# A change to a kernel

A Trainium2 kernel in Tile. Each change is traced through the code before it is run; then its result is given, and at the end why.

## The inputs

From the reference program:

~~~python
D_MODEL = 1024
BATCH = 1
SEQ = 256
DEPTH = 2
N_META = 16
BLOCK = 128
META_PAD = BLOCK - N_META
HEAD_DIM = 64
ROPE_THETA = 10000.0
NORM_EPS = 1e-6
NEG_INF = -1e30
SWA_HEADS = D_MODEL // (2 * HEAD_DIM)
SWA_KV_HEADS = SWA_HEADS // 4
SWA_GROUP = SWA_HEADS // SWA_KV_HEADS
SWA_WINDOW = 128
SWA_WIDTH = SWA_HEADS * HEAD_DIM
SWA_KV_WIDTH = SWA_KV_HEADS * HEAD_DIM
CONV_CHANNELS = D_MODEL // 2
CONV_WIDTH = 31
CONV_LN_EPS = 1e-5
SB_HEADS = D_MODEL // HEAD_DIM
SB_WIDTH = SB_HEADS * HEAD_DIM
AB_SPLITS = (SWA_WIDTH, SWA_KV_WIDTH, SWA_KV_WIDTH, SWA_WIDTH, 2 * CONV_CHANNELS, CONV_CHANNELS)
AB_IN = sum(AB_SPLITS)
AB_MIX = SWA_WIDTH + CONV_CHANNELS
SB_SPLITS = (SB_WIDTH, SB_WIDTH, SB_WIDTH, SB_WIDTH)
SB_IN = sum(SB_SPLITS)
N_EVEN = (DEPTH + 1) // 2
N_ODD = DEPTH // 2
N_EVEN_2 = (DEPTH + 1) // 2
N_ODD_2 = DEPTH // 2
EPS = 1e-6
GM_GROUPS = 4
GM_CH = D_MODEL // 8
GM_WIDTH = GM_GROUPS * GM_CH
GM_CHUNK = 128
POOL_WINDOWS = (2, 4, 8, 16)
def setup_inputs(seed=0):
    out = dict(first_inputs(seed))
    for name, value in second_inputs(seed + 1).items():
        if name != "x":
            out[name + "_2"] = value
    return out
def setup_inputs(seed=0):
    import zlib
    import numpy as np
    out = dict(_drawn_inputs(seed))
    spreads = {}
    factors = {'ab_sinks': 7.86,
     'ab_conv_ln_b': 3.14,
     'ada_b_2': 3.335,
     'norm_mix_2': 8.0,
     'norm_ffn_2': 43.177,
     'ev_g_v_2': 42.52,
     'ev_b_s_2': 30.042,
     'ev_pool_scale_2': 21.957,
     'od_lam_q1_2': 64.0,
     'od_lam_k1_2': 64.0,
     'od_lam_q2_2': 200.0,
     'od_lam_k2_2': 8.0,
     'od_g_sub_2': 200.0,
     'final_norm_2': 22.788}
    for name, (base, spread) in spreads.items():
        noise = np.random.default_rng([zlib.crc32(name.encode()), seed]).standard_normal(out[name].shape)
        drawn = base * np.exp(spread * noise) if base else spread * noise
        out[name] = __import__('jax').numpy.asarray(drawn.astype(out[name].dtype))
    for name, factor in factors.items():
        out[name] = (out[name] * factor).astype(out[name].dtype)
    return out
~~~

## The kernel

This version passes the check below. Parts that the changes do not touch are left out, as marked.

~~~python
from contextlib import ExitStack
import math
import numpy as np
import concourse.bass as bass
import concourse.tile as tile
from concourse import _compat, mybir
from concourse._compat import with_exitstack
from concourse.act_sets import SETS as _ACT_SETS
def _quiet(*args, **kwargs):
    pass
for _mod in (_compat, bass):
    for _name in ("log", "logger"):
# ... lines 13 to 28 left out
D = 1024
NX = 256
NM = 16
T1 = NX + NM
KC = D // P
NEG = -1.0e30
def _consts():
# ... lines 36 to 62 left out
    mm = np.full((P, NM), NEG, f)
    mm[:NM] = swa[:NM, :NM]
    c["mM"] = mm
# ... lines 66 to 70 left out
    xq = np.arange(NX) + NM
    kc = r + NM + P
    mc = np.where((r[:, None] >= 112) & (kc[:, None] < xq[None, -16:]), 0.0, NEG)
    c["sb"] = np.concatenate([np.where(r[:, None] < xq[None, :], 0.0, NEG),
                              np.where(r[:, None] + P < xq[None, 112:], 0.0, NEG), mc, mc], axis=1)
    c["causal"] = np.where(r[None, :] <= r[:, None], 0.0, NEG)
    c["tril_sT"] = (r[:, None] <= r[None, :]).astype(f)
    t = np.arange(NX)
    c["icnt"] = np.broadcast_to(
        np.stack([1.0 / np.minimum(t[:16] + 1, w) for w in (2, 4, 8, 16)])[None], (P, 4, 16))
    out, off = [], {}
    n = 0
    for name, a in c.items():
        a = np.ascontiguousarray(a, dtype=f).reshape(P, -1)
        off[name] = (n, a.shape[1])
        n += a.shape[1]
# ... lines 87 to 92 stand in the diff
        self.tc = tc
        self.nc = tc.nc
        self.a = aps
        self.const_d = const
        self.bgs = []
        self.pend = []
        self.follow = []
        self.hooks = []
        self.steps = []
        self.bg1 = []
        self.ns1 = 0.0
        self.debt = [0.0, 0.0]
        self.n_uid = 0
        self.cur_set = None
        self.pool_share = 0.5
        self.psum = ctx.enter_context(tc.tile_pool(name="psum", bufs=1, space=PSUM))
# ... lines 109 to 113 left out
    SETS = {"Exp": "natural_log_exp_and_others", "Ln": "natural_log_exp_and_others",
            "Sigmoid": "sigmoid_and_others", "Silu": "silu_and_others", "Sin": "silu_and_others",
            "Gelu": "gelu_and_others", "Sqrt": "sqrt_and_others"}
    def table(self, func):
        name = self.SETS[func]
        if self.cur_set != name:
            self.cur_set = name
            i = [n.name for n in _ACT_SETS].index(name)
            self.nc.scalar.add_instruction(mybir.InstLoadActFuncSet(
                name=self.nc.get_next_instruction_name(), act_func_set_id=i, ins=[], outs=[]))
    def act(self, out, in_, func, **kw):
        if func in self.SETS:
            self.table(func)
        self.nc.scalar.activation(out=out, in_=in_, func=getattr(ACTF, func), **kw)
    def mark(self, name):
        _MARKS.append((name, int(self.nc.get_next_instruction_name().split("-")[1])))
    BANKS = {"aux": 2, "s": 2, "mm": 4}
# ... lines 131 to 135 left out
    def tick(self, ns):
        for i, (lane, n) in enumerate(((self.bgs, ns), (self.bg1, self.ns1))):
# ... lines 138 to 215 left out
    def w_spec(self, w, cols, kc=KC):
        out = []
        for m0 in cols:
            def dma(raw, m0=m0):
                self.nc.sync.dma_start(
                    raw[:, :kc * 256].rearrange("p (k m) -> p k m", k=kc),
                    w[:, m0:m0 + 256].rearrange("(k p) m -> p k m", p=P))
            out.append(("w", dma, kc // 4))
        return out
    def o_spec(self, w, order=range(KC)):
        out = []
        order = list(order)
        for m0 in range(0, w.shape[1], 512):
            for i in range(0, len(order), 4):
# ... lines 230 to 235 left out
                out.append(("w", dma, 2))
        return out
    def u_spec(self, u):
        out = []
        for r0 in range(0, u.shape[0], 256):
# ... lines 241 to 245 left out
            out.append(("u", dma, 2))
        return out
    def v_spec(self, v):
        out = []
        for r0 in range(0, v.shape[0], 256):
# ... lines 251 to 254 left out
            out.append(("v", dma, 2))
        return out
    def after_unit(self, ns):
        for todo in (self.follow, self.pend):
            if todo is self.follow:
                self.follow = later = []
            else:
                self.pend = []
            for f in todo:
                g = f()
                if g is not None:
                    later.append(g)
        if self.hooks:
            self.hooks.pop(0)()
        if self.steps:
            try:
                next(self.steps[0])
            except StopIteration:
                self.steps.pop(0)
        self.tick(ns)
# ... lines 275 to 281 stand in the diff
            ps = [self.bank(tags[e % len(tags)]) for _ in range(2)]
            nu = kc // 4
            for j in range(nu):
                hi, lo = self.take()
                pw = ((hi, hhi), (lo, hhi), (hi, hlo))
                if e == 0:
                    order = [(pas, mm, kk) for kk in range(4) for pas in range(3) for mm in range(2)]
                else:
                    order = [(pas, mm, kk) for pas in range(3) for mm in range(2) for kk in range(4)]
                n_of = [0, 0]
                for pas, mm, kk in order:
                    w, x = pw[pas]
                    o = kk * 256 + mm * P
                    n_of[mm] += 1
                    nc.tensor.matmul(ps[mm][:, :T], w[:, o:o + P], x[:, j * 4 + kk, :T],
                                     start=(j == 0 and n_of[mm] == 1),
# ... lines 298 to 304 stand in the diff
        order = list(order)
        for e in range(n):
            ps = [self.bank("mm") for _ in range(4)]
            nu = len(order) // 2
            for j in range(nu):
                if e == 0 and need is not None:
                    need(j)
                hi, lo = self.take()
                for mm in range(4):
                    for pas, (w, x) in enumerate(((hi, hhi), (hi, hlo), (lo, hhi))):
                        for kk in range(2):
                            o = kk * 512 + mm * P
                            nc.tensor.matmul(ps[mm][:, :T], w[:, o:o + P], x[:, order[j * 2 + kk], :T],
                                             start=(j == 0 and pas == 0 and kk == 0),
                                             stop=(j == nu - 1 and pas == 2 and kk == 1))
                    if j == nu - 1:
                        g = consume(4 * e + mm, ps[mm][:, :T])
                        if g is not None:
                            self.follow.append(g)
                self.after_unit(ns)
# ... lines 325 to 328 left out
    def rsqrt(self, r, ss, n, eps, pool, tag):
        nc = self.nc
        w = r.shape[-1]
        self.act(r, ss, "Ln", scale=1.0 / n, bias=self.eps[:r.shape[0], eps:eps + 1])
# ... lines 333 to 363 left out
    def pre_norm(self, l, i):
        g = self.per.tile([P, KC], F32, name=self.uid("gain"))
# ... lines 366 to 368 left out
        s = mod[:, :8].unsqueeze(2).to_broadcast([P, KC, 2])
# ... lines 370 to 376 left out
    def scale(self, x, gain):
# ... lines 378 to 382 left out
        def f(c):
            self.act(self.h[0][:, c, :n], x[:, c, :], "Identity", scale=gain[:, c:c + 1])
            if c:
                low(c - 1)
            if c == KC - 1:
                low(c)
        return f
    def stats(self, x, T, pool, r):
        nc = self.nc
        sq = [pool.tile([P, 4, T], F32, name=self.uid("sq"), tag=f"sq{i}", bufs=1) for i in range(2)]
        def squares():
            self.act(sq[0], x[:, :4, :], "Square")
            self.act(sq[1], x[:, 4:, :], "Square")
        def tree():
            nc.vector.tensor_add(sq[0], sq[0], sq[1])
            nc.vector.tensor_add(sq[0][:, :2, :], sq[0][:, :2, :], sq[0][:, 2:, :])
            nc.vector.tensor_add(sq[0][:, 0, :], sq[0][:, 0, :], sq[0][:, 1, :])
        def total():
# ... lines 401 to 407 stand in the diff
        sc = self.scratch
        xin = sc[:, 256:2304].rearrange("p (t d) -> p t d", t=2)
        mt = sc[:NM, 2304:3328]
        vr0, vr, ar, self.cwr = sc[:8, 3328:3456], sc[:85, :P], sc[:104, P:2 * P], sc[:124, 3456:3584]
        rows = [("ab_pre_norm", a["ab_pre_norm"][0], 8), ("ab_post_norm", a["ab_post_norm"][0], 8),
                ("sb_pre_norm", a["sb_pre_norm"][0], 8), ("sb_post_norm", a["sb_post_norm"][0], 8),
                ("norm_mix0", a["norm_mix_2"][0], 8), ("norm_mix1", a["norm_mix_2"][1], 8),
                ("norm_ffn0", a["norm_ffn_2"][0], 8), ("norm_ffn1", a["norm_ffn_2"][1], 8),
                ("final_norm", a["final_norm_2"], 8),
                ("conv_b", a["ab_conv_b"][0], 4), ("conv_ln_g", a["ab_conv_ln_g"][0], 4),
                ("conv_ln_b", a["ab_conv_ln_b"][0], 4), ("ev_g_v", a["ev_g_v_2"][0], 4),
                ("pool_scale", a["ev_pool_scale_2"][0], 4), ("g_sub", a["od_g_sub_2"][0], 1)]
        self.vec = per.tile([P, 93], F32, name="vec")
        self.adab = per.tile([P, 104], F32, name="adab")
        self.cact = per.tile([P, KC], F32, name="cact")
        self.mod = [per.tile([P, 48], F32, name=f"mod{l}") for l in range(2)]
        self.h = [per.tile([P, KC, T1], F32R, name=f"h{i}") for i in range(2)]
# ... lines 425 to 446 left out
        ps = self.bank("aux")
# ... lines 448 to 450 left out
        for c in range(KC):
            ps = self.bank("mm")
# ... lines 453 to 464 left out
        def vectors():
# ... lines 466 to 471 left out
            self.follow.append(out)
        self.vectors = vectors
    def ada(self, l, half, raw_at, acc_at, row, nbuf):
# ... lines 475 to 485 left out
        def total(p):
# ... lines 487 to 494 left out
        for n in range(12):
# ... lines 496 to 498 left out
            for k in range(4):
# ... lines 500 to 508 left out
                if k == 2 and k4 == 0 and p:
                    total(p - 1)
                yield 660.0
        yield 1320.0
        total(5)
# ... lines 514 to 517 left out
        ps = self.aux_ps()
# ... lines 519 to 539 left out
    def ab_specs(self):
# ... lines 541 to 543 left out
        return (self.w_spec(a["ab_w_in"][0], cols) + out[:1] + self.w_spec(a["ab_w_pw2"][0], [0, 256], kc=4) + out[1:])
    def post_in(self, y, acc, gain, T, pool):
        nc = self.nc
        last = {}
        def consume(m, ps):
            self.act(y[:, m, :], ps, "Identity", scale=gain[:, m:m + 1])
            sq = acc
            if m:
                sq = pool.tile([P, T], F32, name=self.uid("psq"), tag="psq", bufs=2)
            self.act(sq, ps, "Square")
            if m:
                if m > 1:
                    nc.vector.tensor_add(acc, acc, last[m - 1])
                last[m] = sq
            if m == KC - 1:
                nc.vector.tensor_add(acc, acc, sq)
        return consume
    def post_r(self, acc, T, pool):
        ps = self.bank("aux")
# ... lines 563 to 566 left out
    def ab_layer(self, pool):
        nc, a, T = self.nc, self.a, T1
# ... lines 569 to 584 left out
        ch = pool.tile([P, KC, T], F32R, name="cat_hi")
        cl = pool.tile([P, KC, T], F32R, name="cat_lo")
# ... lines 587 to 591 left out
        def conv_w():
# ... lines 593 to 598 left out
            self.follow.append(out)
        self.hooks += self.stats(self.xT, T, pool, r) + [conv_w]
# ... lines 601 to 632 left out
        def rope(ps, dst, last=None):
# ... lines 634 to 668 left out
        def consume(m, ps):
            if m < 4 or 10 <= m < 14:
                half, c = divmod(m % 10, 4)
                half, c, isa = m // 10, 2 * (m // 10) + m % 2, (m % 10) // 2
                if not isa:
                    nc.vector.tensor_mul(sg[:, c, :], ps, r)
                    self.act(sg[:, c, :], sg[:, c, :], "Sigmoid")
                    nc.gpsimd.tensor_mul(sg[:, c, :], sg[:, c, :], r)
                else:
                    nc.vector.tensor_mul(up[:, c, 30:], ps, sg[:, c, :])
                    if c == 3:
                        h = (K3 + 32) // 2
                        self.bg1.append(conv_pool(3, K3, (cv[:, 3, :], part[:, 1, :])))
                        self.bgs.append(taps((3, K3, h, part[:, 2, :]), (3, h, 31, part[:, 3, :])))
                    elif c == 2:
                        self.bgs.append(taps((2, 0, 16, cv[:, 2, :]), (2, 16, 31, part[:, 0, :])))
                    elif c == 1:
                        self.bgs.append(taps((0, 0, 31, cv[:, 0, :]), (1, 0, 31, cv[:, 1, :])))
                return
            if m == 4:
                return rope(ps, kr, keys)
            if m == 5:
                return vals(ps)
            if m < 10:
                if m == 9:
                    self.pool_share = 1.0
                return rope(ps, qr[:, m - 6, :], (lambda: self.steps.append(att())) if m == 9 else None)
            nc.vector.tensor_mul((ga if m < 18 else gb)[:, (m - 14) % 4, :], ps, r)
        qts = [(0, NM, NM, mM), (NM, P, NM + P, mA), (NM + P, P, T, mB)]
        kts = [(0, NM), (NM, P), (NM + P, P)]
        def att():
# ... lines 700 to 709 left out
            def scores(qi, hs):
                q0, nq, nk, mask = qts[qi]
                out = []
                for par in range(2):
# ... lines 714 to 719 left out
                    out.append((ps, mine))
# ... lines 721 to 795 left out
            late = []
            for step in plan:
                todo, late = late, []
                for f in todo:
                    f()
                for f, *args in step:
                    g = f(*args)
                    if g is not None:
                        late.append(g)
                yield
        def layer_norm(rest):
            sq = pool.tile([P, 4, T], F32, name="lnsq", tag="sq0")
            rl = pool.tile([P, T], F32, name="lnr")
            def total(x):
# ... lines 810 to 813 left out
            def mean():
# ... lines 815 to 818 left out
                ps = total(cv)
# ... lines 820 to 823 left out
            def var():
                ps = total(sq)
# ... lines 826 to 832 left out
                    self.split(zh[:, c, :], zl[:, c, :], z)
                self.act(gb, gb, "Silu")
            return [mean, var]
        def c_out(m, ps):
            t = pool.tile([P, T], F32, name=self.uid("co"), tag="ao", bufs=2)
            nc.vector.tensor_mul(t, ps, gb[:, m, :])
            self.split(ch[:, 4 + m, :], cl[:, 4 + m, :], t)
        def need(j):
            if j == 0:
                while self.steps or self.follow or self.pend:
                    self.after_unit(800.0)
                self.drain()
                self.hooks += layer_norm(None)
            if j == 2:
                self.flush()
                self.mark('ab_pw2')
# ... lines 849 to 855 stand in the diff
        sq = pool.tile([P, T], F32, name="absq", tag="vT")
        self.linear_o(2, (ch, cl), T, self.post_in(y, sq, self.v["ab_post_norm"], T, pool), need=need)
        self.mark('ab_post')
        r2 = self.post_r(sq, T, pool)
        nxt = self.scale(self.xT, self.v["sb_pre_norm"])
        for c in range(KC):
            t = pool.tile([P, T], F32, name=self.uid("pt"), tag="hn", bufs=3)
            nc.vector.tensor_mul(t, y[:, c, :], r2)
            nc.gpsimd.tensor_add(self.xT[:, c, :], self.xT[:, c, :], t)
            nxt(c)
    def sb_specs(self):
        a = self.a
        cols = ([2048 + 256 * e for e in range(4)] + [c for e in range(4) for c in (256 * e, 1024 + 256 * e)]
                + [3072 + 256 * e for e in range(4)])
        return self.w_spec(a["sb_w_in"][0], cols) + self.o_spec(a["sb_w_out"][0])
    def sb_layer(self, pool):
        nc, a, T = self.nc, self.a, T1
# ... lines 873 to 875 left out
        q = tl([P, KC, NX], "sbq")
        qC = tl([P, KC, 32], "sbqC")
        k = tl([P, KC, T], "sbk")
        vs = [tl([P, D], f"sbv{i}") for i in range(3)]
        go = tl([P, KC, NX], "sbgo")
        oh = pool.tile([P, KC, NX], F32R, name="sbo_hi")
        ol = pool.tile([P, KC, NX], F32R, name="sbo_lo")
# ... lines 883 to 885 left out
        self.hooks += self.stats(self.xT, T, pool, r)
# ... lines 887 to 892 left out
        def consume(m, ps):
            if m < 8:
                vt = pool.tile([P, T], F32, name=self.uid("vt"), tag="vt", bufs=2)
                nc.vector.tensor_mul(vt, ps, r)
                def turn():
                    tp = self.bank("aux")
                    for i, k0 in enumerate((0, P, NM + P)):
                        nc.tensor.transpose(tp[:, i * P:(i + 1) * P], vt[:, k0:k0 + P], self.ident)
                    def out():
                        for i in range(3):
                            if i == 1:
                                self.act(vs[i][:, m * P:(m + 1) * P], tp[:, i * P:(i + 1) * P], "Copy")
                            else:
                                nc.vector.tensor_copy(vs[i][:, m * P:(m + 1) * P], tp[:, i * P:(i + 1) * P])
                    return out
                return turn
            if m < 24:
                e, i = divmod(m - 8, 4)
                c = 2 * e + i % 2
                if i < 2:
                    nc.vector.scalar_tensor_tensor(out=q[:, c, :], in0=ps[:, NM:], scalar=0.125, in1=r[:, NM:],
                                                   op0=ALU.mult, op1=ALU.mult)
                    for j in range(2):
                        nc.vector.tensor_copy(qC[64 * j:64 * j + 64, c, 16 * j:16 * j + 16],
                                              q[64 * j:64 * j + 64, c, NX - 16:])
                else:
                    nc.vector.tensor_mul(k[:, c, :], ps, r)
                    if m == 11:
                        self.steps.append(self.sb_attention(pool, tri, mask, q, qC, k, vs, values))
            else:
                c = m - 24
                t = pool.tile([P, NX], F32, name=self.uid("g"), tag="g", bufs=2)
                nc.vector.tensor_mul(t, ps[:, NM:], r[:, NM:])
                if c in here:
                    self.act(t, t, "Silu")
                    gated(c, go[:, c, :], t)
                else:
                    self.act(go[:, c, :], t, "Silu")
                    here.add(c)
        def values(c, op):
            if c in here:
                gated(c, op, go[:, c, :])
            else:
# ... lines 936 to 942 stand in the diff
        self.mark('sb_out')
        self.nxt = self.enter(0, 0) if self.chain else None
        sq = tl([P, NX], "sbsq")
        self.linear_o(2, (oh, ol), NX, self.post_in(y, sq, self.v["sb_post_norm"], NX, pool), ns=1320)
        r2 = self.post_r(sq, NX, pool)
        for c in range(KC):
            t = pool.tile([P, NX], F32, name=self.uid("pt"), tag="pt", bufs=3)
            nc.vector.tensor_mul(t, y[:, c, :], r2)
            nc.gpsimd.tensor_add(self.x2[:, c, :], self.xT[:, c, NM:], t)
            if self.nxt is not None:
                self.nxt(c)
    def sb_attention(self, pool, tri, mask, q, qC, k, vs, values):
        nc = self.nc
        NA, NB = NX, 144
        NE = NA + NB
        zps, zt, es, sps, rps = {}, {}, {}, {}, {}
# ... lines 959 to 968 left out
        def z_out(hd):
# ... lines 970 to 975 left out
            self.act(e, e, "Ln", bias=self.ones[:, 0:1])
# ... lines 977 to 1028 left out
    def ev_layer(self, pool):
        nc, a, T = self.nc, self.a, NX
# ... lines 1031 to 1052 left out
        ch = pool.tile([P, KC, T], F32R, name="ycat_hi")
        cl = pool.tile([P, KC, T], F32R, name="ycat_lo")
        for t in (pz, *pp):
            nc.gpsimd.memset(t[:, :, :pad], 0.0)
        def ws_turn():
# ... lines 1058 to 1063 left out
            self.follow.append(out)
        def center():
# ... lines 1066 to 1071 left out
                self.act(sq, z, "Square", accum_out=var[:, n:n + 1])
        def norm_v():
            self.rsqrt(rv, var, 512, 0, pool, "v")
            for n in range(2):
                nc.vector.tensor_scalar(out=vz[:, n, :], in0=vz[:, n, :], scalar1=rv[:, n:n + 1], scalar2=None,
                                        op0=ALU.mult)
        def gates(g0):
            sp = self.bank("s")
            for g in (g0, g0 + 1):
                for n in range(2):
                    o = ((g - g0) * 2 + n) * P
                    nc.tensor.matmul(sp[:, o:o + P], vz[:, n, g * P:(g + 1) * P], wsT[:, g, :], start=True, stop=True)
            def out():
                for g in (g0, g0 + 1):
                    o = (g - g0) * 2 * P
                    nc.vector.scalar_tensor_tensor(
                        out=sv[:, g], in0=sp[:, o:o + 2 * P].rearrange("p (n t) -> p n t", n=2),
# ... lines 1089 to 1098 stand in the diff
            nc.vector.tensor_copy(b, ps[:, T:T + 1])
            t = pool.tile([P, T], F32, name=self.uid("sb"), tag="sb", bufs=4)
            nc.vector.tensor_mul(t, ps[:, :T], r)
            return t, b
        def pooled(g, t, b):
            z = pz[:, g, :]
            self.act(z[:, pad:], t, "Identity", bias=b)
            cur = z
            w = 2 << g
            for k in range(g + 1):
                oth = pp[k % 2][:, g % 2, :]
                nc.vector.tensor_add(oth[:, pad:], cur[:, pad:], cur[:, pad - (1 << k):pad + T - (1 << k)])
                cur = oth
            d = p0[:, g, :]
            nc.vector.scalar_tensor_tensor(out=d, in0=cur[:, pad:], scalar=1.0 / w, in1=z[:, pad:],
                                           op0=ALU.mult, op1=ALU.subtract)
            nc.vector.tensor_mul(d[:, :pad], cur[:, pad:2 * pad], icnt[:, g, :])
# ... lines 1116 to 1127 left out
        def consume(m, ps):
            t, b = scale_bias(ps)
            if 4 <= m < 8:
                return pooled(m - 4, t, b)
            self.act(t, t, "Gelu", bias=b)
            if m < 4:
                def turn():
                    tp = self.bank("aux")
                    for n in range(2):
                        nc.tensor.transpose(tp[:, n * P:(n + 1) * P], t[:, n * P:(n + 1) * P], self.ident)
                    def out():
                        nc.vector.tensor_copy(vz[:, :, m * P:(m + 1) * P],
                                              tp[:, :T].rearrange("p (n c) -> p n c", n=2))
                    return out
                return turn
            g = m - 8
# ... lines 1144 to 1150 stand in the diff
        self.linear_o(2, (ch, cl), T, self.residual(g1, nxt), self.EV_ORDER, ns=1320)
    def residual(self, g, nxt=None):
        def consume(m, ps):
            self.nc.vector.scalar_tensor_tensor(out=self.x2[:, m, :], in0=ps, scalar=g[:, m:m + 1],
                                                in1=self.x2[:, m, :], op0=ALU.mult, op1=ALU.add)
            if nxt is not None:
                nxt(m)
        return consume
    def od_specs(self):
        a = self.a
        cols = [c for e in range(4) for c in (256 * e, 1024 + 256 * e)] + [2048 + 256 * e for e in range(4)]
        return self.w_spec(a["od_w_in_2"][0], cols) + self.o_spec(a["od_w_out_2"][0])
    def angles(self, pool):
        nc = self.nc
        tl = lambda name, dt=F32: pool.tile([P, NX], dt, name=name, tag="ang_" + name, bufs=1)
        inv = self.cload(pool, "inv2")
# ... lines 1167 to 1170 left out
        def reduce():
            nc.vector.memset(hp, math.pi / 2)
            nc.vector.tensor_copy(ang, pi)
            nc.vector.tensor_scalar(out=ang, in0=ang, scalar1=inv, scalar2=None, op0=ALU.mult)
            magic = 12582912.0
            nc.vector.tensor_scalar(out=kf, in0=ang, scalar1=1.0 / (2 * math.pi), scalar2=magic,
                                    op0=ALU.mult, op1=ALU.add)
            nc.vector.tensor_scalar(out=kf, in0=kf, scalar1=magic, scalar2=None, op0=ALU.subtract)
            rest = 2 * math.pi
            for i in range(4):
                if i < 3:
                    q = 2.0 ** (math.floor(math.log2(rest)) - 7)
                    part = math.floor(rest / q) * q
                else:
                    part = float(np.float32(rest))
                rest -= part
                nc.vector.scalar_tensor_tensor(out=ang, in0=kf, scalar=-part, in1=ang, op0=ALU.mult, op1=ALU.add)
            lim = 3.1415925
            nc.vector.tensor_scalar(out=ang, in0=ang, scalar1=lim, scalar2=-lim, op0=ALU.min, op1=ALU.max)
        def table():
            self.act(sin, ang, "Sin")
            self.act(kf, ang, "Abs")
            self.act(cos, kf, "Sin", scale=-1.0, bias=hp)
        return cos, sin, reduce, table
    def od_layer(self, pool):
        nc, a, T = self.nc, self.a, NX
# ... lines 1197 to 1199 left out
        r = tl([P, T], "r")
        rot = self.cload(pool, "rot")
        causal = self.cload(pool, "causal")
        cos, sin, reduce, table = self.angles(pool)
        lv = tl([P, 4, 64], "lv")
        for i, n in enumerate(("q1", "k1", "q2", "k2")):
            nc.sync.dma_start(lv[:, i, :], a[f"od_lam_{n}_2"][0].partition_broadcast(P))
        lam = tl([P, 2], "lam")
        lm = tl([P, 2, 64], "lm")
        lv4 = lv.rearrange("p (m two) d -> p m two d", two=2)
        gs = tl([P, 1], "gs")
        def lambdas():
            nc.vector.tensor_mul(lm, lv4[:, :, 0, :], lv4[:, :, 1, :])
            nc.vector.tensor_reduce(out=lam, in_=lm, axis=AX.X, op=ALU.add)
            self.act(lam, lam, "Exp")
            nc.vector.tensor_sub(lam[:, 0:1], lam[:, 0:1], lam[:, 1:2])
# ... lines 1216 to 1223 stand in the diff
        oh = pool.tile([P, KC, T], F32R, name="odo_hi")
        ol = pool.tile([P, KC, T], F32R, name="odo_lo")
        def rope(dst, t, last):
            rp = self.bank("aux")
            nc.tensor.matmul(rp[:, :T], rot, t, start=True, stop=True)
            nc.gpsimd.tensor_mul(dst, t, cos)
            def out():
                t2 = pool.tile([P, T], F32, name=self.uid("rt"), tag="rt", bufs=2)
                nc.vector.tensor_mul(t2, rp[:, :T], sin)
                nc.gpsimd.tensor_add(dst, dst, t2)
                if last is not None:
                    self.bgs.append(att(last))
            return out
        def turn(c, t):
            tp = self.bank("aux")
            for n in range(2):
                nc.tensor.transpose(tp[:, n * P:(n + 1) * P], t[:, n * P:(n + 1) * P], self.ident)
            def out():
                nc.vector.tensor_copy(vv[:, :, c * P:(c + 1) * P], tp[:, :T].rearrange("p (n c) -> p n c", n=2))
                if c % 2:
                    self.bgs.append(values(c // 2))
            return out
        def consume(m, ps):
            b = pool.tile([P, 1], F32, name=self.uid("b"), tag="b", bufs=4)
            nc.vector.tensor_copy(b, ps[:, T:T + 1])
            t = pool.tile([P, T], F32, name=self.uid("sb"), tag="sb", bufs=4)
            nc.vector.tensor_mul(t, ps[:, :T], r)
            self.act(t, t, "Identity", bias=b)
            if m < 16:
                e, i = divmod(m, 4)
                c = 2 * e + i % 2
                return lambda: rope((q if i < 2 else k)[:, c, :], t, e if i == 3 else None)
            return lambda: turn(m - 16, t)
        aT = {}
        def att(e):
# ... lines 1259 to 1261 left out
            for qt in range(2):
                nk = P * (qt + 1)
                pss = []
                for mp in range(2):
# ... lines 1266 to 1270 left out
                    pss.append(ps[:, :2 * nk].rearrange("p (h k) -> p h k", h=2))
# ... lines 1272 to 1308 left out
        def values(e):
            op = self.bank("s")
            at = aT.pop(e)
            for qt in range(2):
                for i in range(2):
                    hd = 2 * e + i
                    for kt in range(qt + 1):
                        nc.tensor.matmul(op[:, (2 * qt + i) * P:(2 * qt + i + 1) * P], at[:, i, qt + kt, :],
                                         vv[:, kt, hd * P:(hd + 1) * P], start=(kt == 0), stop=(kt == qt))
# ... lines 1318 to 1333 left out
            yield 1300.0
            tp = self.bank("s")
            for i in range(2):
                for qt in range(2):
                    nc.tensor.transpose(tp[:, i * T + qt * P:i * T + (qt + 1) * P], o[:, 2 * qt + i, :], self.ident)
            yield 1300.0
            tv = tp.rearrange("p (h t) -> p h t", h=2)
            sl = slice(2 * e, 2 * e + 2)
            self.act(oh[:, sl, :], tv, "Identity", scale=gs)
            nc.vector.scalar_tensor_tensor(out=ol[:, sl, :], in0=tv, scalar=gs, in1=oh[:, sl, :].bitcast(F32),
                                           op0=ALU.mult, op1=ALU.subtract)
            done[0] = e + 1
        done = [0]
        def need(j):
            while done[0] <= j:
                if self.bgs:
                    self.debt[0] = 1.0
# ... lines 1351 to 1357 stand in the diff
    def peer_specs(self, l):
        a = self.a
        return (self.w_spec(a["peer_w_q_2"][l].rearrange("d h k -> d (h k)"), range(0, 2048, 256))
                + self.u_spec(a["peer_u_2"][l]) + self.v_spec(a["peer_v_2"][l]))
    def peer(self, l, after=None):
        nc, a, T = self.nc, self.a, NX
        tc = self.tc
        with ExitStack() as st:
            big = st.enter_context(tc.tile_pool(name=f"slots{l}", bufs=1))
            NA = 96
            slots = big.tile([P, NA * NX], F32, name=f"slots{l}")
            self.slots = slots
            def sc(o, n, dt=None):
                v = slots[:, o:o + n]
                return v if dt is None else v.bitcast(dt)
            gain, sh, g2 = self.norm
# ... lines 1374 to 1381 left out
            pu = st.enter_context(tc.tile_pool(name=f"pu{l}", bufs=1))
            def top16(jobs, ns):
                for x, m, ix in jobs:
                    nc.vector.max(out=m[:, 0:8], in_=x)
                yield ns
                for x, m, ix in jobs:
                    nc.vector.max_index(out=ix[:, 0:8], in_max=m[:, 0:8], in_values=x)
                yield ns
                for x, m, ix in jobs:
                    nc.vector.match_replace(out=x, in_to_replace=m[:, 0:8], in_values=x, imm_value=-3.0e38)
                yield ns
                for x, m, ix in jobs:
                    nc.vector.max(out=m[:, 8:16], in_=x)
                yield ns
                for x, m, ix in jobs:
                    nc.vector.max_index(out=ix[:, 8:16], in_max=m[:, 8:16], in_values=x)
                yield ns
# ... lines 1399 to 1402 left out
            with ExitStack() as s2:
# ... lines 1404 to 1414 left out
                def key_turn(g):
                    tp = self.bank("aux")
                    for i in range(4):
                        nc.tensor.transpose(tp[:, i * P:(i + 1) * P], keys[:, 4 * g + i, :], self.ident)
                    def out():
                        self.act(keysT[:, 4 * g:4 * g + 4, :], tp.rearrange("p (h n) -> p h n", h=4), "Copy")
                    self.follow.append(out)
                def h2_chunks(c0):
                    for c in range(c0, c0 + 2):
                        t = pool.tile([P, T], F32, name=self.uid("hn"), tag="hn", bufs=2)
                        nc.vector.scalar_tensor_tensor(out=t, in0=self.x2[:, c, :], scalar=gain[:, c:c + 1], in1=r,
                                                       op0=ALU.mult, op1=ALU.mult)
                        self.act(h2[:, c, :], t, "Identity", bias=sh[:, c:c + 1])
                    if c0 == 6:
                        nc.scalar.dma_start(self.dr_h[l].rearrange("(c p) t -> p c t", p=P), h2)
                def h2_back():
                    for i in range(4):
                        nc.scalar.dma_start(hp[32 * i:32 * i + 32], self.dr_h[l][256 * i:256 * i + 256]
                                            .rearrange("(b p) t -> p b t", p=32))
# ... lines 1434 to 1445 stand in the diff
                    nc.vector.tensor_copy(b, ps[:, T:T + 1])
                    qs = pool.tile([P, T], F32, name=self.uid("qs"), tag="qs", bufs=4)
                    nc.vector.tensor_mul(qs, ps[:, :T], r)
                    self.act(qs, qs, "Identity", bias=b)
                    def score():
                        for t in range(2):
                            if m % 4 == 0:
                                sps[t] = self.bank("s")
                            nc.tensor.matmul(sps[t][:, (m % 4) * P:(m % 4 + 1) * P], qs[:, t * P:(t + 1) * P],
                                             keysT[:, m, :], start=True, stop=True)
                        if m % 4 == 3:
                            return out
                    def out():
                        for t in range(2):
                            self.act(sco[t][m // 4].rearrange("p h n -> p (h n)"), sps[t], "Copy")
                        self.bgs.append(level1(m // 4))
                        if m == 15:
                            self.bgs.append(level2())
                    return score
# ... lines 1465 to 1544 left out
                todo = {"ab": 0, "mm": 0, "out": 0}
# ... lines 1546 to 1567 left out
                def gate_out(g):
# ... lines 1569 to 1571 left out
                    for buf, i0, i1 in ((slots, 0, NA), (slotb[0], NA, P)):
                        sl = buf.rearrange("p (i t) -> p t i", t=T)[:, 4 * g:4 * g + 4, :]
                        parts.append((sl, i0, min(max(n, i0), i1), i1))
# ... lines 1575 to 1581 left out
                def gates_out():
                    while todo["out"] * 2 + 2 <= todo["mm"]:
                        gate_out(todo["out"])
                        todo["out"] += 1
                def gates_mm():
                    while todo["mm"] < todo["ab"]:
                        gate_mm(todo["mm"])
                        todo["mm"] += 1
                def gates_ab(n):
                    while n > 0 and todo["ab"] < NH:
                        gate_ab(todo["ab"])
                        todo["ab"] += 1
                        n -= 1
                def gelu(i, ps):
                    n = state["g"]
                    sl = slot(i)
                    if n:
                        tmp = pu.tile([P, T], F32, name=self.uid("gtmp"), tag="gtmp", bufs=1)
                        self.act(tmp[:, :n], ps[:, :n], "Gelu")
                        nc.vector.tensor_mul(sl[:, :n], sl[:, :n], tmp[:, :n])
# ... lines 1602 to 1608 stand in the diff
                for i in range(P):
                    gates_out()
                    hi, lo = self.take()
                    ps = self.bank("mm")
                    for pas, (w, x) in enumerate(((hi, hh), (hi, hl), (lo, hh))):
                        for c in range(KC):
                            nc.tensor.matmul(ps[:, :T], w[:, c * P:(c + 1) * P], x[:, c, :],
                                             start=(pas == 0 and c == 0), stop=(pas == 2 and c == KC - 1))
                    gates_mm()
                    if self.pend or self.follow or self.hooks:
                        self.after_unit(0.0)
                        assert i < 8
                    elif not slotb:
                        pq.close()
                        bigb = st.enter_context(tc.tile_pool(name=f"slotsb{l}", bufs=1))
                        slotb.append(bigb.tile([P, (P - NA) * NX], F32, name=f"slotb{l}"))
# ... lines 1625 to 1647 left out
            with ExitStack() as s2:
                pool = pu
                outs = [self.bank("mm") for _ in range(4)]
# ... lines 1651 to 1655 left out
                if after is not None:
                    self.use_ps("aux")
                    self.bgs.append(after)
# ... lines 1659 to 1667 left out
                for i in range(P):
# ... lines 1669 to 1672 left out
                    order = [(pas, c) for pas in range(3) for c in range(KC)]
# ... lines 1674 to 1683 left out
                for c in range(KC):
                    self.residual(g2, nxt)(c, out(c))
    def final(self, pool, out):
        nc, T = self.nc, NX
        r = self.rstd(self.x2, KC, T, D, 0, pool)
        o = pool.tile([P, 2, D], F32, name="o")
        for c in range(KC):
# ... lines 1691 to 1700 left out
def _build(ctx, tc, aps, const, out, stage=99, dbg=None):
# ... lines 1702 to 1705 left out
    def phase(name):
        st = ExitStack()
        return st, st.enter_context(tc.tile_pool(name=name, bufs=1))
# ... lines 1709 to 1726 left out
    k.xT = p1.tile([P, KC, T1], F32, name="xT")
    k.setup()
    if stage in (1, 2, 99):
        st, pool = phase("ab")
        k.ab_layer(pool)
        st.close()
        if stage > 1:
            with ExitStack() as st:
                pool = st.enter_context(tc.tile_pool(name="sb", bufs=1))
                if stage == 99:
                    k.bgs.append(ada0)
# ... lines 1738 to 1742 left out
    if stage in (3, 4, 99):
        k.mark('ev')
        st, pool = phase("ev")
        if stage != 99:
            k.use_ps("aux")
            for _ in ada0:
                pass
        if not k.chain:
            nxt = k.enter(0, 0)
            for c in range(KC):
                nxt(c)
        k.ev_layer(pool)
        st.close()
# ... lines 1756 to 1758 left out
    if stage in (5, 99):
        k.mark('od')
        st, pool = phase("od")
        if stage == 5:
            k.use_ps("aux")
            for _ in k.ada_pool(1):
                pass
        if not k.chain:
            nxt = k.enter(1, 0)
            for c in range(KC):
                nxt(c)
        k.od_layer(pool)
        st.close()
    if stage == 99:
        k.peer(1)
        k.mark('fin')
        st, pool = phase("fin")
        k.final(pool, out)
        st.close()
# ... lines 1778 to 1797 left out
~~~

## The check

Each version is built for the chip and then run in the instruction-level simulator with its race detector on. The run must end, and the outputs must be finite and agree with the reference within bounds. A version can fail by a data race, a semaphore race, a deadlock, NaN or inf, wrong values, a read of memory that it has not written, or a refusal by the build. The simulator fills memory that was never written with NaN and refuses most reads of bytes that still belong to an earlier tile. Tile gives a tile its slot at its first write; tiles of one tag take their slots in the order in which the code first writes them, while other ready work may be reordered; a deadlock over slots is found when the kernel is built.

## Change 1, to the kernel above

~~~diff
--- before.py
+++ after.py
@@ -87,6 +87,8 @@
         out.append(a)
     return np.ascontiguousarray(np.concatenate(out, axis=1)), off
 _CONST, _COFF = _consts()
+def nothing():
+    pass
 class _Kernel:
     def __init__(self, ctx, tc, aps, const):
         self.ctx = ctx
@@ -275,7 +277,7 @@
     def flush(self):
         while self.pend or self.follow or self.hooks:
             self.after_unit(0)
-    def linear(self, n, h, T, consume, kc=KC, ns=1600, tags=("mm",)):
+    def linear(self, n, h, T, consume, kc=KC, ns=1600, tags=("mm",), late=False):
         nc = self.nc
         hhi, hlo = h
         for e in range(n):
@@ -298,7 +300,8 @@
                                      stop=(j == nu - 1 and n_of[mm] == 12))
                 self.after_unit(ns)
             for mm in range(2):
-                self.pend.append(lambda m=2 * e + mm, t=ps[mm]: consume(m, t[:, :T]))
+                f = lambda m=2 * e + mm, t=ps[mm]: consume(m, t[:, :T])
+                self.pend.append((lambda f=f: f) if late and e == 0 else f)
     def linear_o(self, n, h, T, consume, order=range(KC), ns=1600, need=None):
         nc = self.nc
         hhi, hlo = h
@@ -401,7 +404,11 @@
             ps = self.bank("aux")
             nc.tensor.matmul(ps[:, :T], self.ones, sq[0][:, 0, :], start=True, stop=True)
             self.rsqrt(r, ps[:, :T], D, 0, pool, "")
-        return [lambda: (squares(), tree()), total]
+        def first():
+            squares()
+            self.table("Ln")
+            tree()
+        return [first, nothing, total]
     def setup(self):
         nc, per, a = self.nc, self.per, self.a
         self.x2 = per.tile([P, KC, NX], F32, name="x2")
@@ -849,7 +856,7 @@
                 self.linear(2, (zh, zl), T, c_out, kc=4, tags=("aux", "s"))
                 self.flush()
         self.ns1 = 1300.0
-        self.linear(11, self.h, T, consume, ns=2500)
+        self.linear(11, self.h, T, consume, ns=2500, late=True)
         self.pool_share = 0.5
         self.mark('ab_out')
         y = sc[:, :KC * T].rearrange("p (c t) -> p c t", c=KC)
@@ -936,7 +943,7 @@
                 self.act(go[:, c, :], op, "Copy")
                 here.add(c)
         self.use_ps("s")
-        self.linear(16, h, T, consume, ns=1980)
+        self.linear(16, h, T, consume, ns=1980, late=True)
         while self.pend or self.follow or self.steps:
             self.after_unit(0.0)
         y = pool.tile([P, KC, NX], F32, name="sby", tag="sbq")
@@ -1089,10 +1096,8 @@
                         scalar=self.v["ev_g_v"][:, g:g + 1],
                         in1=bs[:, g, :].unsqueeze(1).to_broadcast([P, 2, P]), op0=ALU.mult, op1=ALU.add)
             self.follow.append(out)
-        def nothing():
-            pass
         st = self.stats(self.x2, T, pool, r)
-        self.hooks += [st[0], st[1], nothing, ws_turn, nothing, nothing, center, norm_v, nothing,
+        self.hooks += st + [ws_turn, nothing, nothing, center, norm_v, nothing,
                        lambda: gates(0), lambda: gates(2)]
         def scale_bias(ps):
             b = pool.tile([P, 1], F32, name=self.uid("b"), tag="b", bufs=4)
@@ -1144,7 +1149,7 @@
             nc.vector.tensor_mul(t, t, sv[:, g].rearrange("p n t -> p (n t)"))
             self.split(ch[:, g, :], cl[:, g, :], t)
         self.use_ps("s")
-        self.linear(6, h, T + 2, consume, ns=1320)
+        self.linear(6, h, T + 2, consume, ns=1320, late=True)
         self.mark('ev_out')
         assert not self.bgs
         nxt = self.enter(0, 1) if self.chain else None
@@ -1216,8 +1221,7 @@
             nc.vector.tensor_scalar(out=lam[:, 0:1], in0=lam[:, 0:1], scalar1=lam_init, scalar2=None, op0=ALU.add)
             nc.vector.tensor_scalar(out=gs, in0=self.v["g_sub"], scalar1=1.0 - lam_init, scalar2=None, op0=ALU.mult)
         st = self.stats(self.x2, T, pool, r)
-        self.hooks += [st[0], lambda: (table(), st[1]()), lambdas]
-        reduce()
+        self.hooks += st + [lambda: (reduce(), table()), lambdas]
         q = tl([P, KC, T], "odq")
         k = tl([P, KC, T], "odk")
         vv = tl([P, 2, D], "odv")
@@ -1351,7 +1355,7 @@
                     self.tick(0.0)
                 else:
                     self.after_unit(0.0)
-        self.linear(12, h, T + 2, consume, ns=2600)
+        self.linear(12, h, T + 2, consume, ns=2600, late=True)
         self.mark('od_out')
         nxt = self.enter(1, 1) if self.chain else None
         self.linear_o(2, (oh, ol), T, self.residual(g1, nxt), ns=2600, need=need)
@@ -1434,12 +1438,10 @@
                 def h2_split(c0):
                     for c in range(c0, c0 + 4):
                         self.split(hh[:, c, :], hl[:, c, :], hp[:, c, :])
-                def nothing():
-                    pass
                 st2 = self.stats(self.x2, T, pool, r)
                 kt = [lambda g=g: key_turn(g) for g in range(4)]
                 hc = [lambda c=c: h2_chunks(c) for c in (0, 2, 4, 6)]
-                self.hooks += [st2[0], lambda: (st2[1](), kt[0]()), hc[0], hc[1], kt[1], hc[2], hc[3], nothing, kt[2],
+                self.hooks += [st2[0], st2[1], lambda: (st2[2](), kt[0]()), hc[0], hc[1], kt[1], hc[2], hc[3], kt[2],
                                nothing, h2_back, nothing, kt[3], nothing, lambda: h2_split(0), lambda: h2_split(4)]
                 def consume(m, ps):
                     b = pool.tile([P, 1], F32, name=self.uid("b"), tag="b", bufs=4)
@@ -1602,7 +1604,7 @@
                     if n < T:
                         self.act(sl[:, n:], ps[:, n:T], "Gelu")
                     state["u"] = i + 1
-                self.linear(8, h, T + 2, consume, ns=2400)
+                self.linear(8, h, T + 2, consume, ns=2400, late=True)
                 prev = None
                 self.mark('U')
                 due = 0.0
~~~

### Trace

1. The hunks in order.
- `nothing` moves to module level.
- `linear` gains `late`; at `e == 0` the pend entry becomes `lambda f=f: f`. This touches `pend`, `follow` and the lifetime of the first two "mm" banks.
- `stats` returns `[first, nothing, total]`, so `r` is written one hook later; `first` adds `self.table("Ln")`.
- ab, sb: `late=True`.
- ev: hooks become `st + [ws_turn, ...]`; `late=True`.
- od: hooks become `st + [lambda: (reduce(), table()), lambdas]`; the early `reduce()` goes; this touches `ang`, `kf`, `hp`, `cos`, `sin`, `lam`, `gs`; `late=True`.
- peer: `st2[1]` inserted, the `nothing` after `hc[3]` removed; `late=True`.

2. The schedule. With `kc=8`, `nu = 2`, so group e calls `after_unit` twice: U(2e+1), U(2e+2). Each call runs the old `follow`, then `pend`, then one hook; returned functions go into the new `follow`. Hook n runs at Un if the hook list is empty on entry.
- Before: consume(0,1) at U3, their returns at U4.
- After: the wrapper runs at U3 and returns `f`; consume(0,1) runs at U4 from `follow`; their returns run at U5, ahead of consume(2,3) from `pend`.
- consume(2e, 2e+1) stays at U(2e+3) for e ≥ 1, returns at U(2e+4).
- The defaults `f=f`, `m=`, `t=` bind per trip, so m = 0 and 1 stay distinct.

3. Is `r` written before its first read? `total` is hook 3 and runs at the end of U3. `nc.vector.tensor_mul(t, ps[:, :T], r)` is first traced at U4. All five `linear` calls that follow a `stats` carry `late=True`. The pw2 call `self.linear(2, (zh, zl), T, c_out, kc=4, ...)` reads `gb`, not `r`. The write precedes the read.

4. Are the first banks overwritten before they are read? `BANKS` gives "mm" 4 slots. Group 0 takes two, group 1 the other two, and group 2 requests banks after U4, where consume(0,1) has been traced. The deferral fits. The body of `bank` is left out.

5. The added `self.table("Ln")`. Its ScalarE neighbours are two `Square` activations before it and, later, the `Ln` of `rsqrt`. It sets `cur_set`; any other set-bound `act` in between changes `cur_set`, and `act` then reloads through `if func in self.SETS: self.table(func)`. The load has `ins=[], outs=[]` and touches no tile.

6. od, `cos` and `sin`. The writers are `self.act(sin, ang, "Sin")` and `self.act(cos, kf, "Sin", scale=-1.0, bias=hp)` in `table`, now hook 4, at the end of U4. The readers are `nc.gpsimd.tensor_mul(dst, t, cos)` in `rope` and `tensor_mul(t2, rp[:, :T], sin)` in its `out`.
- Is `rope` traced before `table`? consume(0) at U4 only returns `lambda: rope(...)`; that runs at U5, and `out` at U6. So `table` at U4 comes first.
- `reduce()` precedes `table()` in the tuple, so `hp`, `ang` and `kf` are written before their reads.
- `lambdas` moves from U3 to U5. `att(0)` is queued by `out` for m = 3: consume U5, `rope` U6, `out` U7. `lam` and `gs` exist by then.

7. od, "aux" banks (2 slots). U3: `total`. U5: rope 0, rope 1. U6: `follow` holds out 0, out 1, rope 2, rope 3, since `follow` ran before `pend` at U5. Both reads are traced ahead of the next two `self.bank("aux")` calls. U7: out 2, out 3. Tags "sb" and "b" (bufs=4) hold t0..t3 at U5; t4 arrives at U7, after rope 0 read t0 at U5.

8. sb. `turn` follows the same pattern: turn 0,1 at U5; out 0,1 then turn 2,3 at U6. Tag "vt" has bufs=2: vt2 is written at U5 from `pend`, after turn 0 and turn 1 read vt0 and vt1 from `follow` in the same call. The slot is released by an instruction traced earlier, so no cycle forms. Last trip: the `while self.pend or self.follow or self.steps` loop is unchanged.

9. ev. Old list: `st[0], st[1], nothing, ws_turn, ...`; new: `first, nothing, total, ws_turn, ...`. `ws_turn` stays at 4, `center` at 7, `norm_v` 8, `gates` 10 and 11.
- `center` needs all of `vz`: out 0,1 at U6, turn 2,3 at U6, out 2,3 in `follow` at U7, before hook 7.
- "aux": `ws_turn` runs at U4 and appends its `out` after turn 0,1, so U5 runs turn 0, turn 1, then that `out`. If `ws_turn` held an "aux" bank, turn 1 would be the third allocation. turn 1 would then wait for the `out` that frees the bank; that `out` depends on the U4 transposes, which TensorE issues earlier. Which bank tag `ws_turn` takes is left out.

10. ab. Hooks are `first, nothing, total, conv_w`; `conv_w` moves from U3 to U4, and the `out` it appends from U4 to U5. Order m = 0,1 (`sg`) at U4, then m = 2,3 (`up`) at U5, keeps `sg` written before `tensor_mul(up[:, c, 30:], ps, sg[:, c, :])`.
- Do the taps read weights before they are written? `taps(...)` for c = 1 is queued by consume(3) at U5 from `pend`; the `out` of `conv_w` runs earlier in U5 from `follow`. The order holds with no margin.
- consume(0,1) return `None`, so no "aux" bank is taken at U5. The bodies of `conv_w` and `taps` are left out.

11. peer. The list keeps 16 entries for 16 units. New positions: `st2[2]` with `kt[0]` 3, `hc[0]` 4, `hc[1]` 5, `kt[1]` 6, `hc[2]` 7, `hc[3]` 8, `kt[2]` 9, `h2_back` 11, `kt[3]` 13.
- `h2_chunks` reads `r` at U4, after `total` at U3.
- `keysT[:, 0:4]`: `out` at U4; `score` for m = 0 at U5.
- `keysT[:, 4:8]`: `kt[1]` at U6, `out` in `follow` at U7; consume(4) at U7 returns `score`, which runs at U8.
- m = 8 scores at U12 (`out` at U10); m = 12 at U16 (`out` at U14).
- `sps[t]` is allocated at `m % 4 == 0`: score 0,1 at U5, score 2,3 at U6, `out` at U7, score 4 at U8. Two "s" banks suffice.
- Hook 3 takes both "aux" banks; `kt[1]` asks three units later.
- The `dr_h` store stays traced (U8) before `h2_back` (U11).

12. Weighing. No printed line shows a read traced before its write, a bank reused before its reader, or a new operand or allocation. The open points include the bank tag in `ws_turn` and the left-out bodies in ab. The riskiest moved access is `nc.gpsimd.tensor_mul(dst, t, cos)`; it is closed by `return lambda: rope(...)`, which defers it to U5, after `lambda: (reduce(), table())` at U4. The version is expected to pass.

Verdict before the run: it passes the check (chance of passing: 80 in 100).

### Result

The version passed the check.

## Why change 1 passed

A near version read memory that it had not written, or went out of bounds:

~~~text
RuntimeError: Attempt to read data for sbuf tensor cos_16482 (id: 1952) accessed memory that's potentially conflicting with
  - slots0_4800 (line 1372, 
~~~

From that version to this one:

~~~diff
--- before.py
+++ after.py
@@ -1222,5 +1222,5 @@
             nc.vector.tensor_scalar(out=gs, in0=self.v["g_sub"], scalar1=1.0 - lam_init, scalar2=None, op0=ALU.mult)
         st = self.stats(self.x2, T, pool, r)
-        self.hooks += st + [reduce, lambda: (table(), lambdas())]
+        self.hooks += st + [lambda: (reduce(), table()), lambdas]
         q = tl([P, KC, T], "odq")
         k = tl([P, KC, T], "odk")
~~~

The change delays `total` by one hook and defers the first group's `consume` by one unit, so every later hook must still be traced before the first read of what it writes. The rule comes from the code: `after_unit` runs `follow`, then `pend`, then one hook, so `follow` work of a unit is traced before that unit's hook.

A tight place is `od_layer`. consume(0) runs at unit 4 and only returns `lambda: rope(...)`. `rope` runs from `follow` at unit 5 and reads `cos` in `nc.gpsimd.tensor_mul(dst, t, cos)`. With `st + [lambda: (reduce(), table()), lambdas]`, `table` is hook 4, so `cos` is written at the end of unit 4, one unit ahead.

The near version has `st + [reduce, lambda: (table(), lambdas())]`, which makes `table` hook 5. `rope` is then traced in unit 5 before `self.act(cos, kf, "Sin", scale=-1.0, bias=hp)`. The message names the tensor, `cos_16482`, and the earlier owner of the bytes, `slots0_4800`, the `slots` tile of `peer`. It does not name the reader; likely it is that `tensor_mul`. Tile orders by traced access, so that read had no producer to wait on; on a chip it would likely take stale bytes for chunks m = 0 and 1 (not run).

The trace in hindsight. The forecast was right. Step 6 decided it: `table` at U4, `rope` at U5, which is the one-unit margin that the near version loses. Step 3 closed the same question for `r`. Step 2 rested on an empty hook list at entry, step 4 on the left-out body of `bank`, step 9 on the left-out bank tag of `ws_turn`, and step 10 on the left-out bodies of `conv_w` and `taps`. The pass settles, for the build and the simulator, that no slot deadlock forms over "aux" in ev and that the taps in ab read no unwritten weights. It settles nothing about the chip.

To carry over. When a change inserts or moves entries in a list of deferred emitters that is drained one per unit, number the units and check for each tile that its writer is traced before its first reader. Include the order inside a unit, where `follow` and `pend` come before the hook.
